# A change to a kernel

A Trainium2 kernel in raw Bass. Each change is traced through the code before it is run; then its result is given, and at the end why.

## The inputs

From the reference program:

~~~python
D_MODEL = 1024
BATCH = 1
SEQ = 1024
DEPTH = 1
DEC_BATCH = 1
DEC_SEQ = 64
PAST_LEN = 512
CHUNK = 64
RWKV_HEADS = 8
RWKV_HD = 64
RWKV_W = RWKV_HEADS * RWKV_HD
DECAY_LORA = 64
AAA_LORA = 64
GATE_LORA = 128
RWKV_SIZES = (RWKV_W, RWKV_W, RWKV_W, DECAY_LORA, AAA_LORA, GATE_LORA)
RWKV_COLS = 3 * RWKV_W + DECAY_LORA + AAA_LORA + GATE_LORA
GN_EPS = 64e-5
SWA_HEADS = 8
SWA_KV_HEADS = 2
SWA_GROUP = SWA_HEADS // SWA_KV_HEADS
SWA_HD = 64
WINDOW = 128
BAND_CHUNKS = WINDOW // CHUNK
MEM_TOKENS = 256
MEM_HEADS = 4
MEM_HD = 128
MEM_W = MEM_HEADS * MEM_HD
N_BRANCH = 3
BR_W = 512
IN_SIZES = (RWKV_COLS, SWA_HEADS * SWA_HD, SWA_KV_HEADS * SWA_HD, SWA_KV_HEADS * SWA_HD, MEM_W, N_BRANCH * D_MODEL)
IN_COLS = RWKV_COLS + SWA_HEADS * SWA_HD + 2 * SWA_KV_HEADS * SWA_HD + MEM_W + N_BRANCH * D_MODEL
D_FF = 2816
CONV_W = 3
RMS_EPS = 1e-6
kernel_name = 'hybrid_rwkv7_swa_sink_mem_convffn_step'
~~~

The reference program's inputs, by name, type and shape:

~~~text
x_prompt: float32 [1, 1024, 1024]
x_sample: float32 [1, 64, 1024]
cache_swa_k: float32 [1, 1, 128, 2, 64]
cache_swa_v: float32 [1, 1, 128, 2, 64]
cache_mem_k: float32 [1, 1, 256, 4, 128]
cache_mem_v: float32 [1, 1, 256, 4, 128]
state_rwkv: float32 [1, 1, 8, 64, 64]
state_shift: float32 [1, 1, 1, 1792]
state_conv: float32 [1, 1, 2, 2816]
mem_prompt: float32 [1, 256, 1024]
norm1_g: float32 [1, 1024]
w_in: float32 [1, 1024, 6144]
rwkv_mu: float32 [1, 1792]
rwkv_w0: float32 [1, 512]
rwkv_w2: float32 [1, 64, 512]
rwkv_a0: float32 [1, 512]
rwkv_a2: float32 [1, 64, 512]
rwkv_g2: float32 [1, 128, 512]
rwkv_kk: float32 [1, 512]
rwkv_ka: float32 [1, 512]
rwkv_rk: float32 [1, 8, 64]
rwkv_ln_g: float32 [1, 512]
rwkv_ln_b: float32 [1, 512]
swa_qn_g: float32 [1, 64]
swa_kn_g: float32 [1, 64]
swa_sink: float32 [1, 8]
mem_norm_g: float32 [1, 1024]
w_mem_kv: float32 [1, 1024, 1024]
mem_qn_g: float32 [1, 128]
mem_kn_g: float32 [1, 128]
w_branch: float32 [1, 3, 512, 1024]
w_out: float32 [1, 1024, 1024]
norm2_g: float32 [1, 1024]
w_up: float32 [1, 1024, 5632]
conv_w: float32 [1, 3, 2816]
conv_b: float32 [1, 2816]
w_down: float32 [1, 2816, 1024]
~~~

## The kernel

This version passes the check below. Parts that the changes do not touch are left out, as marked.

~~~python
from contextlib import ExitStack
import numpy as np
import concourse.bass as bass
from concourse import mybir
F32 = mybir.dt.float32
F32R = mybir.dt.float32r
ACT = mybir.ActivationFunctionType
ALU = mybir.AluOpType
AX = mybir.AxisListType
P = 128
D = 1024
DT = D // P
SEQ, DEC = 1024, 64
CHUNK = 64
WINDOW = 128
KEYS = WINDOW + CHUNK
FF = 2816
FT = FF // P
MEM = 256
R_TILES = 14
A_TILES = 10
GROUPS = ((0, 576), (576, 512))
PROMPT_END = SEQ - GROUPS[1][0]
# ... lines 24 to 45 left out
def cols(tensor, tiles, start, n):
    if isinstance(start, int):
        return tensor[:, tiles, start:start + n]
    return tensor[:, tiles, bass.ds(start, n)]
def copy(eng, dst, src):
    return eng.tensor_scalar(dst, src, 1.0, None, ALU.mult)
# ... lines 52 to 59 left out
        for sem in self.sems:
            self.nc.gpsimd.sem_clear(sem)
        return out
    def sb(self, name, shape, dtype=F32):
        return self.stack.enter_context(self.nc.sbuf_tensor(f"{self.tag}_{name}", shape, dtype))
    def ps(self, name, shape):
        return self.stack.enter_context(self.nc.psum_tensor(f"{self.tag}_{name}", shape, F32))
# ... lines 67 to 76 left out
def vec(c, name, i=0, n=1):
    a = VEC[name][0] + i
    return c.vecs[:, a:a + n]
# ... lines 80 to 82 left out
        sq, total = f.sb("sq", [P, DT, T]), f.sb("total", [P, T])
        xs, y, t = f.sb("xs", [P, T]), f.sb("y", [P, T]), f.sb("t", [P, T])
        xn = f.sb("xn", [P, 3, T])
        ps = f.ps("ps", [P, nb, 512])
# ... lines 87 to 138 left out
def dense_phase(nc, c, tag, T, steps, body, epilogue, slots=2, act_lag=1, store=None):
# ... lines 140 to 143 left out
    with Phase(nc, tag) as f:
# ... lines 145 to 218 left out
        def _(pe):
            def step(i, first):
                for b, (_, kt, x_hi, x_lo, begins, ends) in enumerate(body):
# ... lines 222 to 225 left out
                    for n in range(nb):
                        out = sums[:, a % 2, n, 0:nt]
                        for k in range(kt):
# ... lines 229 to 233 left out
                            mm = pe.matmul(out, wl, xh, start=False, stop=(ends and k == kt - 1))
# ... lines 235 to 250 left out
    body = [((w_at + s, w), DT, c.x_hi, c.x_lo, True, True) for s in range(2)]
    dense_phase(nc, c, tag, T, tiles // 2, body, epilogue)
def rsqrt_act(act, c, xs, t, y, root, r0, xs_ready, n0, scaled=False):
    act.wait_ge(xs_ready, n0)
    act.activation(t, xs, ACT.Ln, scale=LN_SCALE if scaled else 1.0).then_inc(root, 1)
    act.wait_ge(root, r0 + 1)
    act.activation(y, t, ACT.Exp, scale=-0.5,
                   **({"bias": vec(c, "log_half_scale")} if scaled else {})).then_inc(root, 1)
# ... lines 259 to 266 left out
def memory_phase(nc, c):
    with Phase(nc, "mem") as g:
        mem = g.sb("mem", [P, DT, MEM])
        m_hi, m_lo = g.sb("m_hi", [P, DT, MEM], F32R), g.sb("m_lo", [P, DT, MEM], F32R)
        mk = g.sb("mk", [P, 4, MEM])
# ... lines 272 to 283 left out
        body = [((s, c.a["w_mk"]), DT, m_hi, m_lo, True, True) for s in range(2)]
        dense_phase(nc, c, "mem2", MEM, 2, body, epilogue)
        with Phase(nc, "mem3") as f:
# ... lines 287 to 289 left out
            mv = f.sb("mv", [P, 2, 512])
            ps, pv = f.ps("ps", [P, 2, 512]), f.ps("pv", [P, 2, 512])
# ... lines 292 to 310 left out
            def _(pool):
                pool.wait_ge(hi_done, 1)
                pool.tensor_tensor(w_lo[:, :, :], raw[:, :, :], w_hi[:, :, :].bitcast(F32),
                                   ALU.subtract).then_inc(lo_done, 1)
            @block.tensor
            def _(pe):
                pe.wait_ge(squared, 1)
                for n in range(2):
                    mm = pe.matmul(ps[:, n, :], c.ones[:, :], sq[:, 2 * n:2 * n + 2, :].rearrange("p a t -> p (a t)"),
                                   start=True, stop=True)
                mm.then_inc(mean, 1)
                pe.wait_ge(lo_done, 1)
                for n in range(2):
                    tok = slice(n * P, (n + 1) * P)
                    for k in range(DT):
                        pe.matmul(pv[:, n, :], m_hi[:, k, tok], w_hi[:, k, :], start=(k == 0), stop=False)
                        pe.matmul(pv[:, n, :], m_hi[:, k, tok], w_lo[:, k, :], start=False, stop=False)
                        mm = pe.matmul(pv[:, n, :], m_lo[:, k, tok], w_hi[:, k, :], start=False, stop=(k == DT - 1))
                mm.then_inc(mv_sum, 1)
            @block.vector
            def _(dve):
                dve.wait_ge(mean, 1)
                dve.tensor_scalar(xs[:, :, :].rearrange("p (n a) t -> p n (a t)", n=2), ps[:, :, :], 1.0 / P, RMS_EPS,
                                  ALU.mult, ALU.add).then_inc(newton, 1)
                rsqrt_dve(dve, xs[:, :, :], t[:, :, :], y[:, :, :], root, 0, newton, 1)
                dve.scalar_tensor_tensor(mk[:, :, :], mk[:, :, :], vec(c, "mkn"), y[:, :, :], ALU.mult,
                                         ALU.mult).then_inc(newton, 1)
                dve.wait_ge(mv_sum, 1)
                dve.tensor_copy(mv[:, :, :], pv[:, :, :]).then_inc(mv_out, 1)
def attention_prep(nc, c, tag, g, T, pa, kw, vw):
# ... lines 341 to 343 left out
    prompt = T if g == 0 else PROMPT_END
    with Phase(nc, tag) as f:
        sq = f.sb("sq", [P, 2, T])
        xs, t, y = (f.sb(n, [P, n_n, T]) for n in ("xs", "t", "y"))
        ps = f.ps("ps", [P, 2, 2, 512])
        squared, ss, ss_read = f.sem("squared"), f.sem("ss"), f.sem("ss_read")
        root, newton, done, out, v_done, cache = (
            f.sem(n) for n in ("root", "newton", "done", "out", "v_done", "cache"))
        block = f.block()
        @block.sync
        def _(sp):
            if g == 1:
                w0 = WINDOW + PROMPT_END
                sp.dma_start(kw[:, w0:w0 + WINDOW], c.a["cache_k"]).then_inc(cache, 16)
                sp.dma_start(vw[:, w0:w0 + WINDOW], c.a["cache_v"]).then_inc(cache, 16)
# ... lines 359 to 361 left out
                for dst, src in (("o_kp", kw[:, PROMPT_END:PROMPT_END + WINDOW]),
                                 ("o_vp", vw[:, PROMPT_END:PROMPT_END + WINDOW]),
                                 ("o_ks", kw[:, w0 + CHUNK:w0 + KEYS]), ("o_vs", vw[:, w0 + CHUNK:w0 + KEYS])):
                    sp.dma_start(c.a[dst], src).then_inc(out, 16)
                sp.wait_ge(out, 64)
        @block.gpsimd
        def _(pool):
            pool.tensor_copy(vw[:, WINDOW:WINDOW + prompt], pa[:, 5, 0:prompt])
            if g == 0:
                pool.memset(kw[:, 0:WINDOW], 0.0)
                pool.memset(vw[:, 0:WINDOW], 0.0).then_inc(v_done, 1)
            else:
                pool.tensor_copy(vw[:, 2 * WINDOW + prompt:2 * WINDOW + T], pa[:, 5, prompt:T])
                pool.tensor_copy(kw[:, 0:WINDOW], c.kv_carry[:, 0])
                pool.tensor_copy(vw[:, 0:WINDOW], c.kv_carry[:, 1]).then_inc(v_done, 1)
        @block.scalar
        def _(act):
            for n, m in enumerate(normed_tiles):
                if n >= 2:
                    act.wait_ge(ss, n - 1)
                act.activation(sq[:, n % 2], pa[:, m], ACT.Square).then_inc(squared, 1)
            rsqrt_act(act, c, xs[:, :, :], t[:, :, :], y[:, :, :], root, 0, ss_read, n_n)
        @block.tensor
        def _(pe):
            for n, m in enumerate(normed_tiles):
                pe.wait_ge(squared, n + 1)
                if n >= 2:
                    pe.wait_ge(ss_read, n - 1)
                for b in range(nb):
                    mm = pe.matmul(ps[:, n % 2, b, 0:nt], (c.ones_head if m < 5 else c.ones)[:, :],
                                   sq[:, n % 2, b * nt:(b + 1) * nt], start=True, stop=True)
                mm.then_inc(ss, 1)
        @block.vector
        def _(dve):
            for n, m in enumerate(normed_tiles):
                dve.wait_ge(ss, n + 1)
                dve.tensor_scalar(two(xs[:, n], T), ps[:, n % 2, 0:nb, 0:nt], 1.0 / (64 if m < 5 else P), RMS_EPS,
                                  ALU.mult, ALU.add).then_inc(ss_read, 1)
            rsqrt_dve(dve, xs[:, :, :], t[:, :, :], y[:, :, :], root, 0, newton, 0)
            for n, m in enumerate(normed_tiles):
                gain = vec(c, "qn" if m < 4 else "kn" if m == 4 else "mqn")
                if m != 4:
                    dve.scalar_tensor_tensor(pa[:, m], pa[:, m], gain, y[:, n], ALU.mult, ALU.mult).then_inc(done, 1)
                    continue
                ins = dve.scalar_tensor_tensor(kw[:, WINDOW:WINDOW + prompt], pa[:, m, 0:prompt], gain,
                                               y[:, n, 0:prompt], ALU.mult, ALU.mult)
                if g == 1:
                    ins = dve.scalar_tensor_tensor(kw[:, 2 * WINDOW + prompt:2 * WINDOW + T], pa[:, m, prompt:T], gain,
                                                   y[:, n, prompt:T], ALU.mult, ALU.mult)
                ins.then_inc(done, 1)
            if g == 0:
                dve.wait_ge(done, n_n)
# ... lines 414 to 603 stand in the diff
X_R, X_K, X_V, X_B = slice(16, 20), slice(20, 24), slice(24, 28), slice(28, 32)
BD, BD_LOW, BD_LOW_T, BD_OFF_T, BD_UP, UP_INCL = range(6)
N_MASKS = 6
def rwkv_prep(nc, c, tag, g, T, ar):
    nb, nt = pieces(T)
    with Phase(nc, tag) as f:
        mask = f.sb("mask", [P, T])
        half = f.sb("half", [P, 8])
        one_ka = f.sb("one_ka", [P, 4])
        t1, t2, t3, sq = (f.sb(n, [P, 4, T]) for n in ("t1", "t2", "t3", "sq"))
        ps = f.ps("ps", [P, 2, 2, 512])
        setup, d_done, mixed, lora_in = f.sem("setup"), f.sem("d_done"), f.sem("mixed"), f.sem("lora_in")
        prod, tan, dstep, root, newton, a_free = (
            f.sem(n) for n in ("prod", "tan", "dstep", "root", "newton", "a_free"))
        out, g_done, sq_done = f.sem("out"), f.sem("g_done"), f.sem("sq_done")
        read = f.sem("read")
        block = f.block()
        pp = lambda n: ps[:, n % 2, 0:nb, 0:nt]
        raw = ar[:, RAW:RAW + 14, :]
        mix = ar[:, MIX:MIX + 14, :]
        @block.sync
        def _(sp):
            if g == 1:
                sp.wait_ge(d_done, 4)
                sp.dma_start(c.a["o_shp"], c.shift_out[:, 0]).then_inc(out, 16)
                sp.dma_start(c.a["o_shs"], c.shift_out[:, 1]).then_inc(out, 16)
                sp.wait_ge(out, 32)
        @block.gpsimd
        def _(pool):
            pool.memset(mask[:, :], 1.0).then_inc(setup, 1)
            pool.wait_ge(setup, 1)
            pool.memset(mask[:, :].rearrange("p (c t) -> p c t", t=CHUNK)[:, :, 0:1], 0.0).then_inc(setup, 1)
            pool.tensor_scalar(half[:, :], vec(c, "w0", 0, 8), 0.5, None, ALU.mult).then_inc(setup, 1)
            pool.tensor_scalar(one_ka[:, :], vec(c, "ka", 0, 4), -1.0, 1.0, ALU.mult, ALU.add).then_inc(setup, 1)
        @block.vector
        def _(dve):
            dve.tensor_tensor(mix[:, :, 1:T], raw[:, :, 0:T - 1], raw[:, :, 1:T], ALU.subtract).then_inc(d_done, 1)
# ... lines 641 to 643 left out
            else:
                dve.wait_ge(d_done, 1)
                dve.tensor_tensor(mix[:, :, 0], c.shift_carry[:, :], raw[:, :, 0], ALU.subtract).then_inc(d_done, 1)
                dve.tensor_tensor(mix[:, :, PROMPT_END], vec(c, "shift", 0, 14), raw[:, :, PROMPT_END],
                                  ALU.subtract).then_inc(d_done, 1)
                dve.tensor_copy(c.shift_out[:, 0], raw[:, :, PROMPT_END - 1])
                dve.tensor_copy(c.shift_out[:, 1], raw[:, :, T - 1]).then_inc(d_done, 1)
            dve.wait_ge(d_done, 3 if g == 0 else 4)
            for m in range(14):
                dve.scalar_tensor_tensor(mix[:, m], mix[:, m], vec(c, "mu", m), raw[:, m], ALU.mult,
                                         ALU.add).then_inc(mixed, 1)
            dve.wait_ge(mixed, 14)
            dve.wait_ge(tan, 2)
            dve.tensor_scalar(ar[:, X_XG], ar[:, X_XG], 0.5, 0.5, ALU.mult, ALU.add).then_inc(lora_in, 1)
            dve.wait_ge(tan, 2 + 4)
            dve.tensor_scalar(t1[:, :, :], t1[:, :, :], -0.5 * DECAY, -0.5 * DECAY, ALU.mult, ALU.add).then_inc(dstep, 1)
            dve.wait_ge(dstep, 1)
            dve.wait_ge(setup, 4)
            for m in range(4):
                dve.tensor_tensor_scan(ar[:, 4 + m], mask[:, :], t1[:, m], 0.0, ALU.mult, ALU.add)
            dve.wait_ge(tan, 2 + 8)
            dve.tensor_scalar(t2[:, :, :], t2[:, :, :], 0.5, 0.5, ALU.mult, ALU.add).then_inc(dstep, 1)
            for m in range(4):
                ins = dve.tensor_scalar(ar[:, 8 + m], ar[:, 20 + m], vec(c, "kk", m), None, ALU.mult)
            ins.then_inc(dstep, 1)
            dve.wait_ge(dstep, 3)
            for m in range(4):
                ins = dve.tensor_scalar(t3[:, m], t2[:, m], vec(c, "ka", m), one_ka[:, m:m + 1], ALU.mult, ALU.add)
            ins.then_inc(dstep, 1)
# ... lines 673 to 675 left out
            for m in range(4):
                ins = dve.scalar_tensor_tensor(t3[:, m], ar[:, 16 + m], vec(c, "rk", m), ar[:, 20 + m],
                                               ALU.mult, ALU.mult)
            ins.then_inc(dstep, 1)
            for m in range(4):
                dve.wait_ge(prod, 12 + m + 1)
                ins = dve.tensor_scalar(two(t1[:, m], T), pp(12 + m), 1e-24, None, ALU.max)
                ins.then_inc(read, 1)
# ... lines 684 to 692 left out
        def _(act):
# ... lines 694 to 696 left out
            act.activation(ar[:, X_XG], ar[:, X_XG], ACT.Tanh, scale=0.5).then_inc(tan, 1)
            act.wait_ge(setup, 4)
            for m in range(8):
                act.wait_ge(prod, m + 1)
                dst = t1 if m < 4 else t2
                act.activation(two(dst[:, m % 4], T), pp(m), ACT.Tanh, bias=half[:, m:m + 1], scale=0.5).then_inc(tan, 1)
            for m in range(4):
# ... lines 704 to 706 left out
                act.activation(two(ar[:, 12 + m], T), pp(8 + m), ACT.Copy).then_inc(g_done, 1)
# ... lines 708 to 711 left out
        def _(pe):
            def product(n, lhs, rhs, lo, hi):
                for b in range(nb):
                    mm = pe.matmul(ps[:, n % 2, b, 0:nt], lhs, rhs[lo:hi, b * nt:(b + 1) * nt], start=True, stop=True)
# ... lines 716 to 741 left out
def rwkv_scan(nc, c, tag, g, T, ar, o):
    n_chunks = T // CHUNK
    C = CHUNK
    with Phase(nc, tag) as f:
        two_of = lambda name, shape: [f.sb(f"{name}{u}", shape) for u in range(2)]
# ... lines 747 to 753 left out
        off_t, lk_bd, mb, mk = two_of("off_t", [P, 4, P]), two_of("lk_bd", [P, 4, P]), two_of("mb", [P, 4, C]), (
            two_of("mk", [P, 4, C]))
        x, sa, s0p = f.sb("x", [P, 4, P]), f.sb("sa", [P, 4, P]), f.sb("s0p", [P, 4, P])
        ps = [[f.ps(f"ps{u}{b}", [P, 4, P]) for b in range(3)] for u in range(2)]
# ... lines 758 to 762 left out
        S = {n: f.sem(n) for n in names}
        block = f.block()
        H = [slice(0, 64), slice(64, 128)]
# ... lines 766 to 773 left out
        def is_sample(n):
            return g == 1 and isinstance(n, int) and n == n_chunks - 1
# ... lines 776 to 779 left out
        def pairs(eng, body):
            n_loop = n_chunks // 2 - 1
            pair = lambda i: ((2 * i, 0, False), (2 * i + 1, 1, False))
            end = ((n_chunks - 1, 0, False),) if n_chunks % 2 else pair(n_chunks // 2 - 1)
            body(first_pair, pair(1))
            with eng.Fori(1, n_loop) as i:
                body(pair(i), pair(i + 1))
            if n_chunks % 2:
                body(pair(n_loop), end)
            body(end, ())
        @block.scalar
        def _(act):
            def decays(us):
                for n, u, early in us:
# ... lines 794 to 796 left out
                    for e in range(2):
                        src = ar[H[e], X_CUM, n * C:(n + 1) * C] if isinstance(n, int) else (
                            ar[H[e], X_CUM, bass.ds(n * C, C)])
                        ins = act.activation(en_bd[u][H[e], :, e * C:(e + 1) * C], src, ACT.Exp, scale=-1.0)
                    ins.then_inc(S["decays"], 1)
            def body(us, nxt):
                for n, u, early in us:
                    act.wait_ge(S["vtok"], n + 1)
                    act.activation(v_bd[u][:, :, :], ps_q[u][:, :, :], ACT.Copy).then_inc(S["vtok_read"], 1)
                for n, u, early in us:
                    act.wait_ge(S["pow2"], n + 1)
                    act.activation(m3[u][:, :, :], ps[u][0][:, :, :], ACT.Copy)
                    act.activation(m4[u][:, :, :], ps[u][1][:, :, :], ACT.Copy).then_inc(S["pow2_read"], 1)
                for n, u, early in us:
                    act.wait_ge(S["tok"], n + 1)
                    act.activation(b_bd[u][:, :, :], ps_q[0][:, :, :], ACT.Copy)
                    act.activation(k_bd[u][:, :, :], ps_q[1][:, :, :], ACT.Copy).then_inc(S["tok_read"], 1)
                for n, u, early in us:
                    act.wait_ge(S["pow4"], n + 1)
                    act.activation(m1[u][:, :, :], ps[u][0][:, :, :], ACT.Copy)
                    act.activation(m2[u][:, :, :], ps[u][1][:, :, :], ACT.Copy).then_inc(S["pow4_read"], 1)
                for n, u, early in us:
                    act.wait_ge(S["pow8"], n + 1)
                    act.activation(m3[u][:, :, :], ps[u][0][:, :, :], ACT.Copy).then_inc(S["pow8_read"], 1)
                for n, u, early in us:
                    act.wait_ge(S["dinv"], n + 1)
                    act.activation(m4[u][:, :, :], ps[u][0][:, :, :], ACT.Copy).then_inc(S["dinv_read"], 1)
                for n, u, early in us:
                    act.wait_ge(S["mprod"], n + 1)
                    act.activation(m1[u][:, :, :], ps[u][1][:, :, :], ACT.Copy).then_inc(S["m_read"], 1)
                decays(nxt)
                for n, u, early in us:
                    act.wait_ge(S["xs"], n + 1)
                    act.activation(x[:, :, :], ps_q[0][:, :, :], ACT.Copy).then_inc(S["xs_read"], 1)
                    act.wait_ge(S["sa"], n + 1)
                    act.activation(sa[:, :, :], ps_q[1][:, :, :], ACT.Copy).then_inc(S["sa_read"], 1)
                    act.wait_ge(S["osum"], n + 1)
                    act.activation(cols(o, slice(0, 4), n * C, C), ps[u][2][:, :, 0:C], ACT.Copy).then_inc(S["o_read"], 1)
# ... lines 835 to 852 left out
            def body(us, nxt):
                for n, u, early in us:
                    pool.wait_ge(S["at_read"], n + 1)
                    pool.tensor_tensor(y[u][:, :, :], m2[u][:, :, :], bc(c.ident[:, :]), ALU.add).then_inc(S["y1"], 1)
                for n, u, early in us:
                    pool.wait_ge(S["low"], n + 1)
                    pool.tensor_tensor(b_bd[u][:, :, :], b_bd[u][:, :, :], pc_of(u), ALU.mult)
                    pool.tensor_tensor(k_bd[u][:, :, :], k_bd[u][:, :, :], pc_of(u), ALU.mult).then_inc(S["hat"], 1)
                for n, u, early in us:
                    if not (early and n == 0):
                        pool.wait_ge(S["state"], n)
                    pool.tensor_tensor(s0p[:, :, :], state_in(n, u)[:, :, :], pc_of(u), ALU.mult).then_inc(S["s0p"], 1)
                    blocks(nxt[u:u + 1])
# ... lines 866 to 882 left out
            def body(us, nxt):
                for n, u, early in us:
                    dve.wait_ge(S["gram"], n + 1)
                    lt = spread(ps[u][1][:, :, 0:C])
                    dve.tensor_tensor(wide(m2[u]), lt, spread_mask(BD_LOW_T), ALU.mult).then_inc(S["at_read"], 1)
                    dve.tensor_tensor(wide(off_t[u]), lt, spread_mask(BD_OFF_T), ALU.mult)
                    dve.tensor_tensor(mb[u][:, :, :], ps[u][1][:, :, C:2 * C], bc(c.masks[:, UP_INCL, 0:C]), ALU.mult)
                    dve.tensor_tensor(wide(lk_bd[u]), spread(ps[u][2][:, :, 0:C]), spread_mask(BD_UP), ALU.mult)
                    dve.tensor_tensor(mk[u][:, :, :], ps[u][2][:, :, C:2 * C], bc(c.masks[:, UP_INCL, 0:C]),
                                      ALU.mult).then_inc(S["mk_read"], 1)
                    dve.wait_ge(S["low"], n + 1)
                    dve.tensor_tensor(m1[u][:, :, :], ps[u][0][:, :, :], mask(BD_LOW), ALU.mult).then_inc(S["low_read"], 1)
                for n, u, early in us:
                    dve.wait_ge(S["pow4"], n + 1)
                    dve.tensor_tensor(y[u][:, :, :], ps[u][2][:, :, :], y[u][:, :, :], ALU.add).then_inc(S["y2_read"], 1)
                for n, u, early in us:
                    dve.wait_ge(S["pow8"], n + 1)
                    dve.wait_ge(S["y2_read"], n + 1)
                    dve.tensor_tensor(y[u][:, :, :], ps[u][1][:, :, :], y[u][:, :, :], ALU.add).then_inc(S["y4_read"], 1)
                for n, u, early in us:
                    dve.wait_ge(S["y8"], n + 1)
                    dve.wait_ge(S["y4_read"], n + 1)
                    dve.tensor_tensor(y[u][:, :, :], ps[u][2][:, :, :], y[u][:, :, :], ALU.add).then_inc(S["y8_read"], 1)
                for n, u, early in us:
                    dve.wait_ge(S["t1"], n + 1)
                    dve.wait_ge(S["y8_read"], n + 1)
                    dve.tensor_tensor(m2[u][:, :, :], ps[u][2][:, :, :], y[u][:, :, :], ALU.add).then_inc(S["t1_read"], 1)
                for n, u, early in us:
                    dve.wait_ge(S["t2"], n + 1)
                    dve.tensor_tensor(m3[u][:, :, :], ps[u][0][:, :, :], y[u][:, :, :], ALU.add).then_inc(S["t2_read"], 1)
                for n, u, early in us:
                    dve.wait_ge(S["t3"], n + 1)
                    dve.tensor_tensor(m2[u][:, :, :], ps[u][1][:, :, :], y[u][:, :, :], ALU.add).then_inc(S["t3_read"], 1)
                for n, u, early in us:
                    dve.wait_ge(S["ssum"], n + 1)
                    dve.wait_ge(S["s0p"], n + 1)
                    dve.tensor_tensor(state_out(u)[:, :, :], ps_q[0][:, :, :], s0p[:, :, :],
                                      ALU.add).then_inc(S["state"], 1)
                    operands(nxt[u:u + 1])
# ... lines 922 to 1013 left out
        ps = f.ps("ps", [P, 2, 2, 512])
        mean, centred, squared, var, root, newton, done = (
            f.sem(n) for n in ("mean", "centred", "squared", "var", "root", "newton", "done"))
        read = f.sem("read")
# ... lines 1018 to 1112 left out
    body = []
# ... lines 1114 to 1116 left out
    dense_phase(nc, c, tag, T, DT, body, epilogue, slots=3, act_lag=2)
def add_phase(nc, c, tag, T, steps, body, base, load=None, store=None):
# ... lines 1119 to 1134 left out
    dense_phase(nc, c, tag, T, steps, body, epilogue, store=store_step if store is not None else None)
# ... lines 1136 to 1201 left out
    body = [((s, c.a["w_up"]), DT, c.x_hi, c.x_lo, True, True) for s in range(2)]
    dense_phase(nc, c, tag, T, FT, body, epilogue, act_lag=2)
# ... lines 1204 to 1210 left out
        c.ident, c.ones, c.ones_head = k.sb("ident", [P, P]), k.sb("ones", [P, P]), k.sb("ones_head", [P, P])
        c.lora = k.sb("lora", [P, 2, 512])
        c.masks = k.sb("masks", [P, N_MASKS, P])
# ... lines 1214 to 1271 left out
                pa = ka.sb("pa", [P, A_TILES, T])
                width = WINDOW + T if g == 0 else 2 * WINDOW + T
                kw, vw = ka.sb("kw", [P, width]), ka.sb("vw", [P, width])
# ... lines 1275 to 1306 left out
    ident = np.eye(P, dtype=np.float32)
# ... lines 1308 to 1310 left out
    masks = np.zeros((P, N_MASKS, P), np.float32)
# ... lines 1312 to 1319 left out
    alibi = np.zeros((P, 3, 4, KEYS), np.float32)
# ... lines 1321 to 1344 left out
    sink = np.asarray(x["swa_sink"][0])
# ... lines 1346 to 1408 left out
~~~

## The check

Each version is built for the chip and then run in the instruction-level simulator with its race detector on. The run must end, and the outputs must be finite and agree with the reference within bounds. A version can fail by a data race, a semaphore race, a deadlock, NaN or inf, wrong values, a read of memory that it has not written, or a refusal by the build. The simulator fills memory that was never written with NaN and refuses most reads of bytes that still belong to an earlier tile.

## Change 1, to the kernel above

~~~diff
--- before.py
+++ after.py
@@ -414,190 +414,278 @@
                 dve.wait_ge(v_done, 1)
                 dve.tensor_copy(c.kv_carry[:, 0], kw[:, T:T + WINDOW])
                 dve.tensor_copy(c.kv_carry[:, 1], vw[:, T:T + WINDOW])
+def wait_past(eng, sem, value):
+    if not (isinstance(value, int) and value <= 0):
+        eng.wait_ge(sem, value)
 def attention_phase(nc, c, tag, g, T, pa, kw, vw, o):
     n_chunks = T // CHUNK
+    C = CHUNK
+    w0 = WINDOW + PROMPT_END
     with Phase(nc, tag) as f:
         alibi = f.sb("alibi", [P, 3, 4, KEYS])
         mk, mv = f.sb("mk", [P, 2, 4, MEM]), f.sb("mv", [P, 2, 2, 512])
-        q, qm = f.sb("q", [P, 4, CHUNK]), f.sb("qm", [P, 4, CHUNK])
-        kwin, vwin = f.sb("kwin", [P, KEYS]), f.sb("vwin", [P, KEYS])
-        s, p = f.sb("s", [P, 4, KEYS]), f.sb("p", [P, 4, KEYS])
-        pm = f.sb("pm", [P, 2, MEM])
-        top, neg, srow, total, inv = (f.sb(n, [P, 4]) for n in ("top", "neg", "srow", "total", "inv"))
-        esink = f.sb("esink", [P, 4])
-        mtop, mneg, mtotal, minv = (f.sb(n, [P, 2]) for n in ("mtop", "mneg", "mtotal", "minv"))
-        vt = f.sb("vt", [P, 2, P])
-        pt, pt_tail, pmt = f.sb("pt", [P, 4, P]), f.sb("pt_tail", [CHUNK, 4, P]), f.sb("pmt", [P, 4, P])
-        ps_s, ps_m = f.ps("ps_s", [P, 2, 512]), f.ps("ps_m", [P, 2, MEM])
-        ps_v = f.ps("ps_v", [P, 4, P])
-        ps_t, ps_tail, ps_mt = f.ps("ps_t", [P, 4, P]), f.ps("ps_tail", [P, 4, P]), f.ps("ps_mt", [P, 4, P])
-        ps_o = f.ps("ps_o", [P, 8, CHUNK])
-        names = ("consts staged swa_scores mem_scores v_turned v_read biased topped shifted sink_exp exps summed "
-                 "inverse scaled turned pt_read tail_read mem_top mem_neg mem_exps mem_inv mem_scaled mem_turned "
-                 "pmt_read pv mem_pv swa_out mem_out").split()
+        two_of = lambda name, shape: [f.sb(f"{name}{u}", shape) for u in range(2)]
+        q_bd, s, p = two_of("q_bd", [P, 4, P]), two_of("s", [P, 4, KEYS]), two_of("p", [P, 4, KEYS])
+        top, neg, srow, total, esink, inv = (
+            two_of(n, [P, 4]) for n in ("top", "neg", "srow", "total", "esink", "inv"))
+        diag, pt, pt_tail = two_of("diag", [P, 4, P]), two_of("pt", [P, 4, P]), two_of("pt_tail", [P, 4, P])
+        qm, pm, mdiag, pmt = f.sb("qm", [P, 4, P]), f.sb("pm", [P, 4, MEM]), f.sb("mdiag", [P, 4, P]), f.sb("pmt", [P, 8, P])
+        mtop, mneg, mtotal, minv = (f.sb(n, [P, 4]) for n in ("mtop", "mneg", "mtotal", "minv"))
+        v_in = f.sb("v_in", [P, P])
+        v_before, v_now = f.sb("v_before", [P, P]), f.sb("v_now", [P, P])
+        v_cache, v_sample = f.sb("v_cache", [P, P]), f.sb("v_sample", [P, P])
+        ps_s, ps_m = f.ps("ps_s", [P, 2, 512]), f.ps("ps_m", [P, 4, MEM])
+        ps_t, ps_tail = f.ps("ps_t", [P, 4, P]), f.ps("ps_tail", [P, 4, P])
+        ps_o, ps_v = f.ps("ps_o", [P, 4, P]), f.ps("ps_v", [P, 4, P])
+        names = ("consts q_staged m_staged v_staged scores biased topped sunk shifted exps summed inverse scaled "
+                 "turned pt_read tail_read pv v_turned v_moved v_read swa_out mem_scores mem_top mem_shifted mem_exps "
+                 "mem_inverse mem_scaled mem_turned pmt_read mem_pv mem_out").split()
         S = {n: f.sem(n) for n in names}
         block = f.block()
-        def plan(c_):
-            if g == 1 and c_ == n_chunks - 1:
-                return WINDOW + PROMPT_END, 2, 1
-            return CHUNK * c_, (c_ if g == 0 and c_ < 2 else 2), 0
-        def chunks(eng, body):
-            peeled = 2 if g == 0 else 1
-            last = n_chunks if g == 0 else n_chunks - 1
-            for i in range(peeled):
-                body(i, i == 0, *plan(i))
-            with eng.Fori(peeled, last) as i:
-                body(i, False, i * CHUNK, 2, 0)
-            if g == 1:
-                body(last, False, *plan(last))
+        H = [slice(0, 64), slice(64, 128)]
+        def is_sample(n):
+            return g == 1 and isinstance(n, int) and n == n_chunks - 1
+        def pair(i):
+            return i, ((2 * i, 0), (2 * i + 1, 1))
+        def pairs(eng, first, body):
+            end = (n_chunks // 2, ((n_chunks - 1, 0),)) if n_chunks % 2 else pair(n_chunks // 2 - 1)
+            first(pair(0))
+            body(pair(0), pair(1))
+            with eng.Fori(1, end[0] - 1) as i:
+                body(pair(i), pair(i + 1))
+            body(pair(end[0] - 1), end)
+            body(end, None)
+        def window(tensor, n):
+            start = w0 if is_sample(n) else n * C
+            return tensor[:, start:start + KEYS] if isinstance(start, int) else tensor[:, bass.ds(start, KEYS)]
         @block.sync
         def _(sp):
-            sp.dma_start(alibi[:, :, :, :], c.a["alibi"]).then_inc(S["consts"], 16)
-            sp.dma_start(mk[:, 0], c.a["o_mk"]).then_inc(S["consts"], 16)
-            sp.dma_start(mv[:, 0], c.a["o_mv"]).then_inc(S["consts"], 16)
-            sp.dma_start(mk[:, 1], c.a["cache_mk"]).then_inc(S["consts"], 16)
-            sp.dma_start(mv[:, 1], c.a["cache_mv"]).then_inc(S["consts"], 16)
+            for dst, src in ((alibi[:, :, :, :], "alibi"), (mk[:, 0], "o_mk"), (mv[:, 0], "o_mv"),
+                             (mk[:, 1], "cache_mk"), (mv[:, 1], "cache_mv")):
+                sp.dma_start(dst, c.a[src]).then_inc(S["consts"], 16)
             sp.wait_ge(S["consts"], 80)
         @block.gpsimd
         def _(pool):
-            def chunk(i, first, win, bias, mem):
-                if not first:
-                    pool.wait_ge(S["swa_scores"], i)
-                    pool.wait_ge(S["mem_scores"], i)
-                    pool.wait_ge(S["v_turned"], i)
-                pool.tensor_copy(q[:, :, :], cols(pa, slice(0, 4), i * CHUNK, CHUNK))
-                pool.tensor_copy(kwin[:, :], kw[:, win:win + KEYS] if isinstance(win, int) else kw[:, bass.ds(win, KEYS)])
-                pool.tensor_copy(vwin[:, :], vw[:, win:win + KEYS] if isinstance(win, int) else vw[:, bass.ds(win, KEYS)])
-                pool.tensor_copy(qm[:, :, :], cols(pa, slice(6, 10), i * CHUNK, CHUNK)).then_inc(S["staged"], 1)
-            chunks(pool, chunk)
+            def stage(m, chunks):
+                nq = C * len(chunks)
+                for n, u in chunks:
+                    wait_past(pool, S["scores"], n - 1)
+                    pool.tensor_tensor(q_bd[u][:, :, :].rearrange("p j (e t) -> p j e t", e=2),
+                                       cols(pa, slice(0, 4), n * C, C).unsqueeze(2).to_broadcast([P, 4, 2, C]),
+                                       c.masks[:, BD].rearrange("p (e t) -> p e t", e=2).unsqueeze(1).to_broadcast(
+                                           [P, 4, 2, C]), ALU.mult).then_inc(S["q_staged"], 1)
+                n0 = chunks[0][0]
+                wait_past(pool, S["v_turned"], m)
+                start = WINDOW + n0 * C
+                nv = C if is_sample(chunks[-1][0]) else nq
+                pool.tensor_copy(v_in[:, 0:nv], vw[:, start:start + nv] if isinstance(start, int) else (
+                    vw[:, bass.ds(start, nv)])).then_inc(S["v_staged"], 1)
+                wait_past(pool, S["mem_scores"], m)
+                pool.tensor_copy(qm[:, :, 0:nq], cols(pa, slice(6, 10), n0 * C, nq)).then_inc(S["m_staged"], 1)
+            pairs(pool, lambda now: stage(*now), lambda now, then: then and stage(*then))
         @block.tensor
         def _(pe):
-            pe.wait_ge(S["consts"], 80)
-            def chunk(i, first, win, bias, mem):
-                pe.wait_ge(S["staged"], i + 1)
-                if not first:
-                    pe.wait_ge(S["biased"], i)
-                    pe.wait_ge(S["v_read"], i)
-                pe.transpose(ps_v[:, 0, :], vwin[:, 0:P], c.ident[:, :])
-                pe.matmul(ps_v[0:CHUNK, 1, :], vwin[:, P:KEYS], c.ident[:, :],
-                          start=True, stop=True).then_inc(S["v_turned"], 1)
+            def scores(n, u):
+                pe.wait_ge(S["q_staged"], n + 1)
+                wait_past(pe, S["biased"], n)
+                keys = window(kw, n)
                 for j in range(4):
+                    mm = pe.matmul(ps_s[:, j // 2, (j % 2) * KEYS:(j % 2 + 1) * KEYS], q_bd[u][:, j, :], keys,
+                                   start=True, stop=True)
+                mm.then_inc(S["scores"], 1)
+            def mem_scores(m, chunks):
+                pe.wait_ge(S["m_staged"], m + 1)
+                wait_past(pe, S["pmt_read"], m)
+                nq = C * len(chunks)
+                for h in range(4):
+                    if is_sample(chunks[-1][0]):
+                        for u in range(2):
+                            mm = pe.matmul(ps_m[H[u], h, :], qm[:, h, H[u]], mk[:, u, h, :], start=True, stop=True)
+                    else:
+                        mm = pe.matmul(ps_m[0:nq, h, :], qm[:, h, 0:nq], mk[:, 0, h, :], start=True, stop=True)
+                mm.then_inc(S["mem_scores"], 1)
+            def turn_values(m, chunks):
+                pe.wait_ge(S["v_staged"], m + 1)
+                wait_past(pe, S["v_read"], m)
+                wait_past(pe, S["mem_out"], m - 1)
+                nv = C if is_sample(chunks[-1][0]) else C * len(chunks)
+                mm = pe.matmul(ps_v[0:nv, 0, :], v_in[:, 0:nv], c.ident[:, :], start=True, stop=True)
+                if isinstance(m, int) and m == 0:
+                    mm = pe.matmul(ps_v[:, 1, :], vw[:, 0:WINDOW], c.ident[:, :], start=True, stop=True)
+                if is_sample(chunks[-1][0]):
+                    pe.matmul(ps_v[:, 1, :], vw[:, w0 + C:w0 + KEYS], c.ident[:, :], start=True, stop=True)
+                    mm = pe.matmul(ps_v[H[1], 2, :], vw[:, w0:w0 + C], c.ident[:, :], start=True, stop=True)
+                mm.then_inc(S["v_turned"], 1)
+            def first(now):
+                pe.wait_ge(S["consts"], 80)
+                m, chunks = now
+                for n, u in chunks:
+                    scores(n, u)
+                turn_values(m, chunks)
+                mem_scores(m, chunks)
+            def body(now, then):
+                m, chunks = now
+                nq = C * len(chunks)
+                for n, u in chunks:
+                    if then and u < len(then[1]):
+                        scores(*then[1][u])
+                    if then and u == 0:
+                        turn_values(*then)
+                    pe.wait_ge(S["scaled"], n + 1)
+                    wait_past(pe, S["pt_read"], n)
+                    wait_past(pe, S["tail_read"], n)
+                    main, tail = (slice(0, P), slice(P, KEYS)) if u == 0 else (slice(C, KEYS), slice(0, C))
+                    for j in range(4):
+                        pe.matmul(ps_t[:, j, :], p[u][:, j, main], diag[u][:, j, :], start=True, stop=True)
+                    for j in range(4):
+                        mm = pe.matmul(ps_tail[H[u], j, :], p[u][:, j, tail], diag[u][:, j, :], start=True, stop=True)
+                    mm.then_inc(S["turned"], 1)
+                    pe.wait_ge(S["v_read"], m + 1)
+                    pe.wait_ge(S["tail_read"], n + 1)
+                    pe.wait_ge(S["pt_read"], n + 1)
+                    if u == 0:
+                        wait_past(pe, S["swa_out"], m)
+                    before, own = (v_cache, v_sample) if is_sample(n) else (v_before, v_now)
+                    v_main, v_tail = (before, own) if u == 0 else (own, before)
                     for e in range(2):
-                        h = slice(64 * e, 64 * e + 64)
-                        mm = pe.matmul(ps_s[h, j // 2, (j % 2) * KEYS:(j % 2 + 1) * KEYS], q[h, j, :], kwin[h, :],
-                                       start=True, stop=True)
-                mm.then_inc(S["swa_scores"], 1)
-                if not first:
-                    pe.wait_ge(S["mem_exps"], i)
+                        out = ps_o[H[e], :, u * C:(u + 1) * C]
+                        pe.matmul(out, v_main[:, H[e]], pt[u][:, :, H[e]], start=True, stop=False)
+                        mm = pe.matmul(out, v_tail[H[u], H[e]], pt_tail[u][H[u], :, H[e]], start=False, stop=True)
+                    mm.then_inc(S["pv"], 1)
+                pe.wait_ge(S["mem_scaled"], m + 1)
+                turned = ps_m[:, :, :].rearrange("p h (a k) -> p (h a) k", a=2)
                 for h in range(4):
-                    mm = pe.matmul(ps_m[64 * (h % 2):64 * (h % 2) + 64, h // 2, :], qm[:, h, :], mk[:, mem, h, :],
-                                   start=True, stop=True)
-                mm.then_inc(S["mem_scores"], 1)
-                pe.wait_ge(S["scaled"], i + 1)
-                if not first:
-                    pe.wait_ge(S["pt_read"], i)
-                    pe.wait_ge(S["tail_read"], i)
-                for j in range(4):
-                    pe.transpose(ps_t[:, j, :], p[:, j, 0:P], c.ident[:, :])
-                for j in range(4):
-                    mm = pe.matmul(ps_tail[0:CHUNK, j, :], p[:, j, P:KEYS], c.ident[:, :], start=True, stop=True)
-                mm.then_inc(S["turned"], 1)
-                pe.wait_ge(S["mem_scaled"], i + 1)
-                if not first:
-                    pe.wait_ge(S["pmt_read"], i)
-                for a in range(4):
-                    mm = pe.transpose(ps_mt[:, a, :], pm[:, a // 2, (a % 2) * P:(a % 2 + 1) * P], c.ident[:, :])
+                    for half in range(2):
+                        mm = pe.matmul(turned[:, 2 * h + half, 0:nq], pm[0:nq, h, half * P:(half + 1) * P],
+                                       mdiag[0:nq, h, 0:nq], start=True, stop=True)
                 mm.then_inc(S["mem_turned"], 1)
-                pe.wait_ge(S["v_read"], i + 1)
-                pe.wait_ge(S["pt_read"], i + 1)
-                pe.wait_ge(S["tail_read"], i + 1)
-                if not first:
-                    pe.wait_ge(S["swa_out"], i)
-                    pe.wait_ge(S["mem_out"], i)
-                for e in range(2):
-                    h = slice(64 * e, 64 * e + 64)
-                    pe.matmul(ps_o[h, 0:4, :], vt[:, 0, h], pt[:, :, h], start=True, stop=False)
-                    mm = pe.matmul(ps_o[h, 0:4, :], vt[0:CHUNK, 1, h], pt_tail[:, :, h], start=False, stop=True)
-                mm.then_inc(S["pv"], 1)
-                pe.wait_ge(S["pmt_read"], i + 1)
+                if then:
+                    mem_scores(*then)
+                pe.wait_ge(S["pmt_read"], m + 1)
+                pe.wait_ge(S["v_read"], m + (2 if then else 1))
+                wait_past(pe, S["mem_out"], m)
                 for h in range(4):
-                    q_ = slice(64 * (h % 2), 64 * (h % 2) + 64)
-                    for half in range(2):
-                        mm = pe.matmul(ps_o[:, 4 + h, :], mv[:, mem, half, h * P:(h + 1) * P],
-                                       pmt[:, 2 * (h // 2) + half, q_], start=(half == 0), stop=(half == 1))
+                    for u, q_ in enumerate(H if is_sample(chunks[-1][0]) else [slice(0, nq)]):
+                        for half in range(2):
+                            mm = pe.matmul(ps_v[:, h, q_], mv[:, u, half, h * P:(h + 1) * P],
+                                           pmt[:, 2 * h + half, q_], start=(half == 0), stop=(half == 1))
                 mm.then_inc(S["mem_pv"], 1)
-            chunks(pe, chunk)
+            pairs(pe, first, body)
         @block.vector
         def _(dve):
-            dve.wait_ge(S["consts"], 80)
-            def chunk(i, first, win, bias, mem):
-                dve.wait_ge(S["swa_scores"], i + 1)
+            def bias_and_top(n, u):
+                bias = n if g == 0 and isinstance(n, int) and n < 2 else 2
+                dve.wait_ge(S["scores"], n + 1)
+                wait_past(dve, S["exps"], n - 1)
                 for a in range(2):
                     ins = dve.scalar_tensor_tensor(
-                        s[:, 2 * a:2 * a + 2, :], ps_s[:, a, 0:2 * KEYS].rearrange("p (j k) -> p j k", j=2), 0.125,
+                        s[u][:, 2 * a:2 * a + 2, :], ps_s[:, a, 0:2 * KEYS].rearrange("p (j k) -> p j k", j=2), 0.125,
                         alibi[:, bias, 2 * a:2 * a + 2, :], ALU.mult, ALU.add)
                 ins.then_inc(S["biased"], 1)
-                dve.wait_ge(S["biased"], i + 1)
-                dve.tensor_reduce(top[:, :], s[:, :, :], AX.X, ALU.max).then_inc(S["topped"], 1)
-                dve.wait_ge(S["mem_scores"], i + 1)
-                dve.tensor_reduce(mtop[:, :], ps_m[:, :, :], AX.X, ALU.max).then_inc(S["mem_top"], 1)
-                dve.wait_ge(S["topped"], 3 * i + 1)
-                dve.tensor_tensor(top[:, :], top[:, :], vec(c, "sink", 0, 4), ALU.max).then_inc(S["topped"], 1)
-                dve.wait_ge(S["mem_top"], i + 1)
-                dve.tensor_scalar(mneg[:, :], mtop[:, :], -float(P) ** -0.5, None, ALU.mult).then_inc(S["mem_neg"], 1)
-                dve.wait_ge(S["topped"], 3 * i + 2)
-                dve.tensor_scalar(neg[:, :], top[:, :], -1.0, None, ALU.mult)
-                dve.tensor_tensor(srow[:, :], vec(c, "sink", 0, 4), top[:, :], ALU.subtract).then_inc(S["topped"], 1)
-                dve.wait_ge(S["v_turned"], i + 1)
-                if not first:
-                    dve.wait_ge(S["pv"], i)
-                dve.tensor_copy(vt[:, 0, :], ps_v[:, 0, :])
-                dve.tensor_copy(vt[0:CHUNK, 1, :], ps_v[0:CHUNK, 1, :]).then_inc(S["v_read"], 1)
-                dve.wait_ge(S["exps"], i + 1)
-                dve.tensor_tensor(total[:, :], total[:, :], esink[:, :], ALU.add).then_inc(S["summed"], 1)
-                dve.wait_ge(S["summed"], i + 1)
-                dve.reciprocal(inv[:, :], total[:, :]).then_inc(S["inverse"], 1)
-                dve.wait_ge(S["inverse"], i + 1)
-                dve.tensor_tensor(p[:, :, :], p[:, :, :], inv[:, :].unsqueeze(2).to_broadcast([P, 4, KEYS]),
-                                  ALU.mult).then_inc(S["scaled"], 1)
-                dve.wait_ge(S["mem_exps"], i + 1)
-                dve.reciprocal(minv[:, :], mtotal[:, :]).then_inc(S["mem_inv"], 1)
-                dve.wait_ge(S["mem_inv"], i + 1)
-                dve.tensor_tensor(pm[:, :, :], pm[:, :, :], minv[:, :].unsqueeze(2).to_broadcast([P, 2, MEM]),
-                                  ALU.mult).then_inc(S["mem_scaled"], 1)
-                dve.wait_ge(S["turned"], i + 1)
-                if not first:
-                    dve.wait_ge(S["pv"], i)
-                dve.tensor_copy(pt_tail[:, :, :], ps_tail[0:CHUNK, :, :]).then_inc(S["tail_read"], 1)
-                dve.wait_ge(S["mem_pv"], i + 1)
-                copy(dve, cols(o, slice(0, 4), i * CHUNK, CHUNK), ps_o[:, 0:4, :]).then_inc(S["swa_out"], 1)
-                copy(dve, cols(o, slice(4, 8), i * CHUNK, CHUNK), ps_o[:, 4:8, :]).then_inc(S["mem_out"], 1)
-            chunks(dve, chunk)
+                dve.wait_ge(S["biased"], n + 1)
+                dve.tensor_reduce(top[u][:, :], s[u][:, :, :], AX.X, ALU.max).then_inc(S["topped"], 1)
+                dve.wait_ge(S["topped"], n + 1)
+                dve.tensor_tensor(top[u][:, :], top[u][:, :], vec(c, "sink", 0, 4), ALU.max).then_inc(S["sunk"], 1)
+                dve.wait_ge(S["sunk"], n + 1)
+                dve.tensor_scalar(neg[u][:, :], top[u][:, :], -1.0, None, ALU.mult)
+                dve.tensor_tensor(srow[u][:, :], vec(c, "sink", 0, 4), top[u][:, :], ALU.subtract).then_inc(S["shifted"], 1)
+            def mem_top(m, chunks):
+                nq = C * len(chunks)
+                dve.wait_ge(S["mem_scores"], m + 1)
+                dve.tensor_reduce(mtop[0:nq, :], ps_m[0:nq, :, :], AX.X, ALU.max).then_inc(S["mem_top"], 1)
+                dve.wait_ge(S["mem_top"], m + 1)
+                wait_past(dve, S["mem_exps"], m)
+                dve.tensor_scalar(mneg[0:nq, :], mtop[0:nq, :], -float(P) ** -0.5, None,
+                                  ALU.mult).then_inc(S["mem_shifted"], 1)
+            def move_values(m, chunks):
+                dve.wait_ge(S["v_turned"], m + 1)
+                if isinstance(m, int) and m == 0:
+                    dve.tensor_copy(v_before[:, :], ps_v[:, 1, :])
+                else:
+                    dve.wait_ge(S["pv"], 2 * m)
+                    dve.tensor_copy(v_before[:, :], v_now[:, :]).then_inc(S["v_moved"], 1)
+                    dve.wait_ge(S["v_moved"], m)
+                if is_sample(chunks[-1][0]):
+                    dve.tensor_copy(v_sample[:, :], ps_v[:, 1, :])
+                    dve.tensor_copy(v_cache[H[1], :], ps_v[H[1], 2, :])
+                nv = C if is_sample(chunks[-1][0]) else C * len(chunks)
+                dve.tensor_copy(v_now[0:nv, :], ps_v[0:nv, 0, :]).then_inc(S["v_read"], 1)
+            def first(now):
+                dve.wait_ge(S["consts"], 80)
+                m, chunks = now
+                for n, u in chunks:
+                    bias_and_top(n, u)
+                move_values(m, chunks)
+                mem_top(m, chunks)
+            def body(now, then):
+                m, chunks = now
+                nq = C * len(chunks)
+                for n, u in chunks:
+                    dve.wait_ge(S["exps"], n + 1)
+                    dve.tensor_tensor(total[u][:, :], total[u][:, :], esink[u][:, :], ALU.add).then_inc(S["summed"], 1)
+                    dve.wait_ge(S["summed"], n + 1)
+                    dve.reciprocal(inv[u][:, :], total[u][:, :]).then_inc(S["inverse"], 1)
+                    dve.wait_ge(S["inverse"], n + 1)
+                    dve.tensor_tensor(diag[u][:, :, :], c.ident[:, :].unsqueeze(1).to_broadcast([P, 4, P]),
+                                      inv[u][:, :].unsqueeze(2).to_broadcast([P, 4, P]), ALU.mult).then_inc(S["scaled"], 1)
+                    if u == 0:
+                        dve.wait_ge(S["mem_exps"], m + 1)
+                        dve.reciprocal(minv[0:nq, :], mtotal[0:nq, :]).then_inc(S["mem_inverse"], 1)
+                        dve.wait_ge(S["mem_inverse"], m + 1)
+                        wait_past(dve, S["mem_turned"], m)
+                        dve.tensor_tensor(mdiag[0:nq, :, :], c.ident[0:nq, :].unsqueeze(1).to_broadcast([nq, 4, P]),
+                                          minv[0:nq, :].unsqueeze(2).to_broadcast([nq, 4, P]),
+                                          ALU.mult).then_inc(S["mem_scaled"], 1)
+                    if then and u < len(then[1]):
+                        bias_and_top(*then[1][u])
+                    dve.wait_ge(S["turned"], n + 1)
+                    dve.tensor_copy(pt_tail[u][H[u], :, :], ps_tail[H[u], :, :]).then_inc(S["tail_read"], 1)
+                if then:
+                    move_values(*then)
+                    mem_top(*then)
+                dve.wait_ge(S["pv"], chunks[-1][0] + 1)
+                copy(dve, cols(o, slice(0, 4), chunks[0][0] * C, nq), ps_o[:, :, 0:nq]).then_inc(S["swa_out"], 1)
+            pairs(dve, first, body)
         @block.scalar
         def _(act):
-            def chunk(i, first, win, bias, mem):
-                act.wait_ge(S["topped"], 3 * i + 3)
-                if not first:
-                    act.wait_ge(S["turned"], i)
+            def exps(n, u):
+                act.wait_ge(S["shifted"], n + 1)
+                wait_past(act, S["turned"], n - 1)
                 for j in range(4):
-                    act.activation(p[:, j, :], s[:, j, :], ACT.Exp, bias=neg[:, j:j + 1], accum_out=total[:, j:j + 1])
-                act.activation(esink[:, :], srow[:, :], ACT.Exp).then_inc(S["exps"], 1)
-                act.wait_ge(S["mem_neg"], i + 1)
-                if not first:
-                    act.wait_ge(S["mem_turned"], i)
-                for a in range(2):
-                    ins = act.activation(pm[:, a, :], ps_m[:, a, :], ACT.Exp, bias=mneg[:, a:a + 1],
-                                         scale=float(P) ** -0.5, accum_out=mtotal[:, a:a + 1])
+                    act.activation(p[u][:, j, :], s[u][:, j, :], ACT.Exp, bias=neg[u][:, j:j + 1],
+                                   accum_out=total[u][:, j:j + 1])
+                act.activation(esink[u][:, :], srow[u][:, :], ACT.Exp).then_inc(S["exps"], 1)
+            def mem_exps(m, chunks):
+                nq = C * len(chunks)
+                act.wait_ge(S["mem_shifted"], m + 1)
+                wait_past(act, S["mem_turned"], m)
+                for h in range(4):
+                    ins = act.activation(pm[0:nq, h, :], ps_m[0:nq, h, :], ACT.Exp, bias=mneg[0:nq, h:h + 1],
+                                         scale=float(P) ** -0.5, accum_out=mtotal[0:nq, h:h + 1])
                 ins.then_inc(S["mem_exps"], 1)
-                act.wait_ge(S["turned"], i + 1)
-                if not first:
-                    act.wait_ge(S["pv"], i)
-                act.activation(pt[:, :, :], ps_t[:, :, :], ACT.Copy).then_inc(S["pt_read"], 1)
-                act.wait_ge(S["mem_turned"], i + 1)
-                if not first:
-                    act.wait_ge(S["mem_pv"], i)
-                act.activation(pmt[:, :, :], ps_mt[:, :, :], ACT.Copy).then_inc(S["pmt_read"], 1)
-            chunks(act, chunk)
+            def first(now):
+                m, chunks = now
+                for n, u in chunks:
+                    exps(n, u)
+                mem_exps(m, chunks)
+            def body(now, then):
+                m, chunks = now
+                nq = C * len(chunks)
+                for n, u in chunks:
+                    act.wait_ge(S["turned"], n + 1)
+                    act.activation(pt[u][:, :, :], ps_t[:, :, :], ACT.Copy).then_inc(S["pt_read"], 1)
+                    if then and u < len(then[1]):
+                        exps(*then[1][u])
+                act.wait_ge(S["mem_turned"], m + 1)
+                wait_past(act, S["mem_pv"], m)
+                turned = ps_m[:, :, :].rearrange("p h (a k) -> p (h a) k", a=2)
+                act.activation(pmt[:, :, 0:nq], turned[:, :, 0:nq], ACT.Copy).then_inc(S["pmt_read"], 1)
+                if then:
+                    mem_exps(*then)
+                act.wait_ge(S["mem_pv"], m + 1)
+                act.activation(cols(o, slice(4, 8), chunks[0][0] * C, nq), ps_v[:, :, 0:nq],
+                               ACT.Copy).then_inc(S["mem_out"], 1)
+            pairs(act, first, body)
 RAW, MIX, EXTRA = 0, 14, 28
 X_BON, X_CUM, X_KK, X_G = slice(0, 4), slice(4, 8), slice(8, 12), slice(12, 16)
 X_WA, X_XG = 14, 15
~~~

### Trace

1. Hunk inventory, in diff order.
   - `wait_past` drops a wait only for a plain int at or below 0.
   - Tiles: chunk-sized ones become pair-sized. `q_bd, s, p, diag, pt, pt_tail` and the small statistics `top, neg, srow, total, esink, inv` are doubled by `u`; `qm, pm, mdiag, pmt` and `mtop, mneg, mtotal, minv` are single; values sit in `v_in, v_before, v_now, v_cache, v_sample`.
   - PSUM: `ps_s, ps_m, ps_t, ps_tail, ps_o, ps_v`. `ps_mt` is gone; `ps_m` and `ps_v` are reused.
   - Control: `chunks` becomes `pairs(first, body)`.
   - Pool builds masked queries and stages values. PE computes scores, turned values, diagonal-scaled transposes and products. DVE does biases, reciprocals, diagonals and value moves. ACT does exps, copies and the memory output.

2. PSUM banks. `ps_s` is 2, `ps_m` is 4*256*4 = 4096 bytes, so 2, and the other four take 1 each: 8 exactly. In `ps_s`, columns reach 2*192 = 384. In `ps_m`, each head's 256 columns stay in one bank. SBUF grows by about 25 KiB per partition: doubled tiles 28.7 KB, memory tiles 12.3 KB, values 2.6 KB, against about 19 KB removed besides alibi, mk and mv. The surrounding allocations are partly left out, so the total cannot be formed.

3. Trips. For g=0, T=576 gives 9 chunks and end `(4, ((8,0),))`. Bodies are 0→1, loop i=1,2, 3→end, end. For g=1, T=512 gives 8 chunks and end pair 3. Bodies are 0→1, loop i=1, 2→3, 3. Every pair is visited once. The sample chunk n=7 appears only with static ints, so `is_sample` sees it.

4. Do key windows match the values? For chunk 2m the window starts at 128m. Main covers the 128 columns in `v_before`; the tail is the first half of `v_now`, read as `v_tail[H[0]]`. For chunk 2m+1 the window starts at 128m+64. Main `slice(C, KEYS)` is 128m+128 to 128m+256, which is `v_now`; the tail is `v_before[H[1]]`. For the sample, w0=576: main is 640..768 in `v_sample`, tail 576..640 in `v_cache[H[1]]`. Width for g=1 is 768, and for g=0 chunk 8 ends at 704 = width. All in bounds.

5. Partly written tiles. In g=1 pair 3 and g=0 pair 4, `nv=64`, so `v_now[0:64]` is fresh. Chunk 6 or 8 has u=0 and reads only `H[0]` of `v_now`. `pt_tail[u]` and `ps_tail` are written and read on `H[u]` alone. `v_cache` is read only on `H[1]`. `pm`, `mdiag`, `minv` stay inside `0:nq`. No unwritten byte is read.

6. Queries. `q_bd` holds `pa` tile j times `c.masks[:, BD]`, giving query column e*64+t nonzero only on head e's partitions. A 128-deep product with `keys` then equals the old per-head 64-deep product. BD is defined below the function but before any call. Its host values are left out; its name and the scan's use fit block-diagonal ones. The operands are SBUF, legal for Pool, with three free dims.

7. Pool reuse. `q_bd[u]` for n waits scores ≥ n-1, which is chunk n-2's matmuls. `v_in` waits `v_turned` ≥ m and `qm` waits `mem_scores` ≥ m. Each meets the last reader exactly.

8. Scores and softmax. PE `scores(n)` waits biased ≥ n, so chunk n-1 has left `ps_s`. DVE waits exps ≥ n-1 before rewriting `s[u]`, `neg[u]`, `srow[u]`. ACT waits turned ≥ n-1 before `p[u]`, `total[u]`, `esink[u]`; turned(n-2) required scaled(n-2), which followed the DVE reads. Reads after writes on DVE pass through biased, topped, sunk, summed and inverse. The Trainium skill warns that DRAIN does not protect these; each has its wait.

9. `diag[u]` is rewritten after exps ≥ n+1, which itself needed turned ≥ n-1. Is `pt_tail[u]` safe now that the direct pv wait is gone? `move_values` for pair m waited pv ≥ 2m earlier on DVE. Chunk n-2 needs pv ≥ n-1, at most 2m, so it is covered. ACT's `pt[u]` inherits that through scaled(n), turned(n).

10. Value moves. At pair 1, DVE waits pv ≥ 2, copies `v_now` to `v_before`, waits `v_moved` ≥ 1, then writes `v_now`. The read of `v_now` follows its write because PE passed `v_read` before pv. A middle move with m=3 waits pv ≥ 6 and `v_moved` ≥ 3. Correct counts.

11. `ps_v` serves turned values and memory output. `turn_values(m')` waits `mem_out` ≥ m'-1; the preceding memory output is pair m'-2's, whose count is m'-1. `mem_pv` of pair m waits `v_read` ≥ m+2, so next values are out before overwriting, or m+1 at the end. ACT reads after `mem_pv`. DVE and ACT reads are separated by these.

12. `ps_m` is overwritten by `turned` after `mem_scaled` ≥ m+1, which follows `mem_exps` ≥ m+1 and the DVE maximum. Next scores wait `pmt_read` ≥ m+1. `mtotal` is rewritten only after `mem_turned` ≥ m. `mneg` waits `mem_exps` ≥ m. `pmt` waits `mem_pv` ≥ m. Closed at each count.

13. Accumulation. In `ps_o`, u=1's start clears bits in the bank and quadrants, not data, and u=0's group is complete by then. Each e finishes main plus tail before the next. `ps_v` halves are consecutive start/stop. The 64-row tail matmuls of u=0 and u=1 use different row tiles, but PE's `tail_read` and `pt_read` ≥ n+1 waits follow turned(n), which PE issues after the previous chunk's products, so these two row tiles never write one quadrant together. `swa_out` ≥ m guards `ps_o` for pair m.

14. Is there a cycle? PE at u=0 needs `v_read` m+1 and `mem_out` m, both finished by the previous pair. `scores(2m+3)` needs biased 2m+3, which DVE issues before waiting turned(2m+1). ACT's exps(then) needs shifted, from the same DVE block. `mem_scores(then)` needs `pmt_read`, given before ACT's `mem_exps(then)`. DVE's `move_values(then)` needs pv, which PE gives before `mem_turned`. PE's last waits need `v_read` m+2, from DVE. The chain descends. With g=0 pair 3, `u < len(then[1])` skips the missing second chunk on DVE, ACT and PE alike.

15. Memory values. The sample pair uses `mk[:, u]` and `mv[:, u]`: prompt memory for chunk 6, cache for chunk 7. `turned[:, 2h+half]` transposes and scales by `mdiag`. Biases: g=0 uses n for 0 and 1, else 2, as before; g=1 always 2. Multiplying by a diagonal inverse matches the old normalisation.

16. Weighing. No fault was found. The riskiest new access is the `ps_v` bank shared by value turning and memory output, closed by `pe.wait_ge(S["v_read"], m + (2 if then else 1))` with `wait_past(pe, S["mem_out"], m - 1)`. Remaining doubt lies in the unseen SBUF total and builder limits on the dynamic patterns. The forecast is a pass.

Verdict before the run: it passes the check (chance of passing: 85 in 100).

### Result

The version passed the check.

## Why change 1 passed

A near version read memory that it had not written, or went out of bounds:

~~~text
RuntimeError: Attempt to read data for sbuf tensor g1at_v_sample (id: 327) accessed memory that's potentially conflicting with
  - g1rs_y1 (line 64, 
~~~

From that version to this one:

~~~diff
--- before.py
+++ after.py
@@ -449,12 +449,10 @@
             return i, ((2 * i, 0), (2 * i + 1, 1))
         def pairs(eng, first, body):
-            n_loop = n_chunks // 2 - 1
             end = (n_chunks // 2, ((n_chunks - 1, 0),)) if n_chunks % 2 else pair(n_chunks // 2 - 1)
             first(pair(0))
             body(pair(0), pair(1))
-            with eng.Fori(1, n_loop) as i:
+            with eng.Fori(1, end[0] - 1) as i:
                 body(pair(i), pair(i + 1))
-            if n_chunks % 2:
-                body(pair(n_loop), end)
+            body(pair(end[0] - 1), end)
             body(end, None)
         def window(tensor, n):
~~~

The easiest place to break is the handover from loop variable to plain integer for the last pair of g=1. The rule comes from the code: `is_sample` demands `isinstance(n, int)`, so a pair reached through a symbolic `Fori` variable, as in the near version, is not treated as the sample.

In the near version `n_loop = n_chunks // 2 - 1` gives 3 for 8 chunks, and `Fori(1, n_loop)` runs i=1 and i=2. At i=2 `then` is pair 3 with a symbolic index. `move_values` therefore skips `dve.tensor_copy(v_sample[:, :], ps_v[:, 1, :])`, and `turn_values` skips the two products that feed `v_sample` and `v_cache`. The later `body(end, None)` carries plain integers, so PE selects `(v_cache, v_sample)` and reads a tile nobody wrote. The message names that read, of `g1at_v_sample`, on bytes conflicting with `g1rs_y1`.

The passing version runs `Fori(1, end[0] - 1)`, which is i=1 only, then `body(pair(end[0] - 1), end)`. That is body(pair 2, pair 3) with integers, so staging, turning and moving for pair 3 all take the sample branch before chunk 7 uses them. For 9 chunks `end[0] - 1` is 3, the same trips as before, so g=0 does not change.

Reuse of `ps_v` and `ps_m` is held by the `v_read`, `mem_out`, `mem_scaled` and `pmt_read` waits. A simulator pass settles nothing about the chip.

The trace in hindsight. The forecast was right. Step 3 decided it: it walked g=1 as "0→1, loop i=1, 2→3, 3" and noted that "The sample chunk n=7 appears only with static ints", which is exactly what the near version lacks. Step 16 nevertheless ranked the `ps_v` bank as the riskiest access, although the near run broke at `v_sample`; step 5 tested partial writes without naming the copy that fills it. Step 6 rested on left-out mask values, and step 2 on a space total that could not be formed. The pass settles both for this build, along with the doubt about dynamic patterns.

To carry over. When a software-pipelined loop prepares the next item, and a special last item is recognised only as a plain integer and its preparation takes a branch of its own, check that the trip preparing it, and not only the trip using it, is peeled out of the dynamic loop, for each chunk count.
